# A change to a kernel

A Trainium2 kernel in Tile. Each change is traced through the code before it is run; then its result is given, and at the end why.

## The inputs

From the reference program:

~~~python
D_MODEL = 1024
BATCH = 1
SEQ = 512
DEPTH = 2
GRID_W = 64
CTX_LEN = 256
D_MIX = D_MODEL
D_RWKV = D_MIX // 4
RWKV_HEAD_DIM = 64
RWKV_HEADS = D_RWKV // RWKV_HEAD_DIM
DECAY_LORA = 64
ICL_LORA = 64
D_CONV = D_MIX // 4
CONV_WIDTH = 3
D_ATTN = D_MIX // 2
DIFF_HEAD_DIM = 64
DIFF_V_DIM = 2 * DIFF_HEAD_DIM
DIFF_HEADS = D_ATTN // DIFF_V_DIM
Q_BLOCK = 128
ROPE_THETA = 10000.0
ROPE_AXIS_DIM = DIFF_HEAD_DIM // 2
NORM_EPS = 1e-6
RWKV_GN_EPS = 64e-5
IN_SPLITS = (D_RWKV, D_RWKV, D_RWKV, DECAY_LORA, DECAY_LORA, ICL_LORA, ICL_LORA, D_RWKV,
             D_CONV, D_CONV, D_CONV, D_CONV,
             D_ATTN, D_ATTN, D_ATTN, D_ATTN)
D_IN = 4 * D_RWKV + 2 * DECAY_LORA + 2 * ICL_LORA + 4 * D_CONV + 4 * D_ATTN
CHUNK = 64
N_LEFT_CHUNKS = 8
BAND = (N_LEFT_CHUNKS + 1) * CHUNK
HEAD_DIM = 64
N_HEADS_A = 8
N_HEADS_B = 8
A_W = N_HEADS_A * HEAD_DIM
B_W = N_HEADS_B * HEAD_DIM
MIX_W = A_W + B_W
REL_CLIP = 256
LRU_WIDTH = D_MODEL
LRU_BLOCKS = 4
CONV_WIDTH_2 = 4
def setup_inputs(seed=0):
    out = dict(first_inputs(seed))
    for name, value in second_inputs(seed + 1).items():
        if name != "x":
            out[name + "_2"] = value
    return out
def setup_inputs(seed=0):
    import zlib
    import numpy as np
    out = dict(_drawn_inputs(seed))
    spreads = {}
    factors = {'rwkv_w_up': 5.761,
     'rwkv_ln_g': 3.906,
     'rwkv_ln_b': 30.235,
     'diff_subln_g': 2.734,
     'rg_b_a_2': 58.555,
     'rg_b_i_2': 27.394}
    for name, (base, spread) in spreads.items():
        noise = np.random.default_rng([zlib.crc32(name.encode()), seed]).standard_normal(out[name].shape)
        drawn = base * np.exp(spread * noise) if base else spread * noise
        out[name] = __import__('jax').numpy.asarray(drawn.astype(out[name].dtype))
    for name, factor in factors.items():
        out[name] = (out[name] * factor).astype(out[name].dtype)
    return out
~~~

## The kernel

This version passes the check below. Parts that the changes do not touch are left out, as marked.

~~~python
import math
from contextlib import ExitStack
import numpy as np
import concourse.bass as bass
import concourse.tile as tile
from concourse import mybir
F32 = mybir.dt.float32
F32R = mybir.dt.float32r
I32 = mybir.dt.int32
AF = mybir.ActivationFunctionType
ALU = mybir.AluOpType
AX = mybir.AxisListType
PSUM = bass.MemoryType.PSUM
DRAM = bass.MemoryType.DRAM
P = 128
D = 1024
KC = 8
TL = 512
TC = 256
T = TL + TC
DEPTH = 2
# ... lines 22 to 27 stand in the diff
    return v.reshape(v.shape[:-1] + (v.shape[-1] // P, P))
class Pack:
    def __init__(self):
        self.parts, self.off, self.n = [], {}, 0
    def add(self, name, arr):
        arr = np.ascontiguousarray(np.asarray(arr, np.float32))
        assert arr.shape[0] == P and arr.ndim == 2, (name, arr.shape)
        self.off[name] = (self.n, arr.shape[1])
        self.parts.append(arr)
# ... lines 37 to 62 left out
    same = (i[:, None] // 64) == (i[None, :] // 64)
# ... lines 64 to 89 left out
def param_pack(a):
    k = Pack()
    for l in range(DEPTH):
# ... lines 93 to 103 left out
        for n in ("norm_mix_pre_2", "norm_mix_post_2", "norm_ffn_pre_2", "norm_ffn_post_2"):
# ... lines 105 to 111 left out
def _wt(w, nk=8):
    K, N = w.shape
    return np.ascontiguousarray(w.reshape(K // (P * nk), nk, P, N // P, P).transpose(3, 0, 2, 1, 4))
def prep(inputs):
    a = {k: np.asarray(v) for k, v in inputs.items()}
    o = {}
    o["xT"] = np.ascontiguousarray(a["x"][0].T.reshape(KC, P, TL).transpose(1, 0, 2))
    o["ctxT"] = np.ascontiguousarray(a["ctx"][0].T.reshape(KC, P, TC).transpose(1, 0, 2))
    o["cc"] = np.ascontiguousarray(np.stack([a["c"][0], a["c_ctx"]], -1).reshape(KC, P, 2).transpose(1, 0, 2))
    o["modw"] = np.ascontiguousarray(a["mod_w"].reshape(2, KC, P, 6, 512).transpose(0, 3, 2, 1, 4))
# ... lines 122 to 126 left out
    o["win2"] = _wt(np.concatenate([aw[:, 0:1024], aw[:, 1536:2560]], 1))[:, 0]
    vw = np.concatenate([aw[:, 1024:1536], aw[:, 2560:3072]], 1)
    o["wv2"] = np.ascontiguousarray(vw.reshape(2, 4, P, 4, 256).transpose(3, 0, 2, 1, 4))
# ... lines 130 to 132 left out
    o["wout2"] = _wt(a["attn_w_out_2"][0])[:, 0]
    o["rgin"] = _wt(a["rg_w_in_2"][0])[:, 0]
    g = np.stack([a["rg_w_a_2"][0], a["rg_w_i_2"][0]], 1)
    o["rgg"] = np.ascontiguousarray(g.reshape(4, 2, 2, P, 256).transpose(0, 3, 1, 2, 4))
    o["rgout"] = _wt(a["rg_w_out_2"][0])[:, 0]
    o["fg"] = np.stack([_wt(a["ffn_w_gate_2"][l])[:, 0] for l in range(2)])
    o["fu"] = np.stack([_wt(a["ffn_w_up_2"][l])[:, 0] for l in range(2)])
    o["fd"] = np.stack([np.ascontiguousarray(a["ffn_w_down_2"][l].reshape(NF, P, KC, P).transpose(2, 1, 0, 3)) for l in range(2)])
# ... lines 141 to 145 left out
def _offsets():
    z = lambda *s: np.zeros(s, np.float32)
    dummy = dict(norm_pre_g=z(2, D), norm_post_g=z(2, D), mod_b=z(2, 3 * D), rwkv_w0=z(2, 2, 256), rwkv_a0=z(2, 2, 256),
                 rwkv_k_k=z(2, 256), rwkv_k_a=z(2, 256), rwkv_ln_g=z(2, 256), rwkv_ln_b=z(2, 256), rwkv_r_k=z(2, 4, 64),
                 conv_w=z(2, 3, 256), diff_subln_g=z(2, P), diff_lambda=z(2, 4, 64), norm_mix_pre_2=z(2, D),
                 norm_mix_post_2=z(2, D), norm_ffn_pre_2=z(2, D), norm_ffn_post_2=z(2, D), rg_conv_w_2=z(1, 4, 1, D),
                 rg_conv_b_2=z(1, D), rg_lambda_2=z(1, D), rg_b_a_2=z(1, 4, 256), rg_b_i_2=z(1, 4, 256))
    return param_pack(dummy).off, const_pack().off, const_pack0().off
class Kern:
# ... lines 155 to 175 left out
    def t(self, pool, shape, tag, bufs=1, dt=F32):
        self.uid += 1
        return pool.tile(list(shape), dt, tag=tag, name=f"{tag}_{self.uid}", bufs=bufs)
    def setup(self):
        nc = self.nc
        self.cp = self.pool("const")
        n = sum(w for _, w in self.poff.values())
        self.par = self.t(self.cp, [P, n], "par")
        n = sum(w for _, w in self.c0off.values())
        self.con0 = self.t(self.cp, [P, n], "con0")
        self.cct = self.t(self.cp, [P, KC, 2], "cct")
# ... lines 187 to 198 left out
    def load_w(self, src, nk=8, ncol=P, gain=None):
        nc = self.nc
        raw = self.t(self.wp, [P, nk, ncol], "wraw", self.wb[0])
        nc.sync.dma_start(out=raw, in_=src)
        hi = self.t(self.wp, [P, nk, ncol], "whi", self.wb[1], F32R)
        lo = self.t(self.wp, [P, nk, ncol], "wlo", self.wb[1], F32R)
        nc.scalar.copy(out=hi, in_=raw)
        nc.vector.tensor_tensor(out=lo, in0=raw, in1=hi.bitcast(F32), op=ALU.subtract)
        return hi, lo
    def split(self, hi, lo, src):
        self.nc.scalar.copy(out=hi, in_=src)
        self.nc.vector.tensor_tensor(out=lo, in0=src, in1=hi.bitcast(F32), op=ALU.subtract)
    def gemm(self, ps, wl, mov, total=None):
        nc = self.nc
        tot = sum(nk for _, _, nk in wl)
        kc = 0
        for hi, lo, nk in wl:
            for k in range(nk):
                for (w, sel) in ((hi, 0), (hi, 1), (lo, 0)):
                    for pp, mv in zip(ps, mov):
                        nc.tensor.matmul(pp, lhsT=w[:, k, :], rhs=mv(kc)[sel], start=(kc == 0 and w is hi and sel == 0),
                                         stop=(kc == tot - 1 and w is lo))
                kc += 1
    def rsqrt_cols(self, pool, src, n, eps=None, floor=None):
        nc = self.nc
        T_ = lambda s, dt=F32: self.t(pool, [P, 24], "rq" + s, 2, dt)[:, 0:n]
        v, m, y = T_("v"), T_("m"), T_("y")
        if eps is not None:
            nc.vector.tensor_scalar(out=v, in0=src, scalar1=float(eps), scalar2=None, op0=ALU.add)
        else:
            nc.vector.tensor_scalar(out=v, in0=src, scalar1=float(floor), scalar2=None, op0=ALU.max)
        nc.vector.tensor_scalar(out=m.bitcast(I32), in0=v.bitcast(I32), scalar1=1, scalar2=None, op0=ALU.logical_shift_right)
        nc.vector.tensor_scalar(out=y.bitcast(I32), in0=m.bitcast(I32), scalar1=-1.0, scalar2=float(0x5F3759DF), op0=ALU.mult, op1=ALU.add)
        for _ in range(3):
            nc.vector.tensor_tensor(out=m, in0=y, in1=y, op=ALU.mult)
            nc.vector.scalar_tensor_tensor(out=m, in0=m, scalar=-0.5, in1=v, op0=ALU.mult, op1=ALU.mult)
            nc.vector.scalar_tensor_tensor(out=y, in0=m, scalar=1.5, in1=y, op0=ALU.add, op1=ALU.mult)
        return y
    def tok_sum(self, ps, sqs, n):
        nc = self.nc
        for b in range(n // P):
            for i, sq in enumerate(sqs):
                nc.tensor.matmul(ps[:, b:b + 1], lhsT=sq[:, b * P:b * P + P], rhs=self.c("ones")[:, 0:1], start=i == 0, stop=i == len(sqs) - 1)
    def bcast(self, pool, ps, cols, nb):
        nc = self.nc
        for b in range(nb):
            dg = self.t(pool, [P, P], "dg", 2)
            nc.vector.tensor_scalar(out=dg, in0=self.c("ident"), scalar1=cols[:, b:b + 1], scalar2=None, op0=ALU.mult)
            nc.tensor.matmul(ps[:, b * P:b * P + P], lhsT=self.c("ones"), rhs=dg, start=True, stop=True)
    def heads_bcast(self, pool, ps, cols):
# ... lines 249 to 292 left out
    def rw_keys(self, l, ks, st):
        nc, R, rp = self.nc, self.R, self.rp
        q = R["coef"]
        pt = self.t(self.pa, [P, 512], "ax", self.nax)
        for hp in range(2):
            sq = self.t(st, [P, T], "st", self.nst)
# ... lines 299 to 302 left out
        for hp in range(2):
            mm = [self.t(st, [P, T], "st", self.nst) for _ in range(2)]
# ... lines 305 to 321 left out
        ps = self.t(self.pa, [P, 8, 64], "ax", self.nax)
# ... lines 323 to 332 left out
    def rw_stage(self, l, d, st, with_y):
# ... lines 334 to 344 left out
        for j, src in ((0, "lw"), (1, "la")):
            ps = self.t(pa, [P, 512], "ax", self.nax)
            th = tmp()
# ... lines 348 to 353 left out
        th, ta = outs
# ... lines 355 to 367 left out
        nc.scalar.activation(pi, cu, AF.Exp, scale=-1.0)
# ... lines 369 to 440 left out
        W = self.t(rp, [P, 8, 64], "W", self.rb)
        ps = self.t(pa, [P, 8, 64], "tx", 1)
# ... lines 443 to 508 left out
    def rw_readout(self, l, tb, zsrc, pool, ax, put):
# ... lines 510 to 519 left out
        ps = ax()
        nc.tensor.matmul(ps, lhsT=self.c("cen"), rhs=yc, start=True, stop=True)
        nc.scalar.copy(out=yc, in_=ps)
        nc.scalar.activation(y1, ps, AF.Square, scale=0.125)
        pt = ax()
        for hp in range(2):
# ... lines 526 to 529 left out
        ps = ax()
# ... lines 531 to 536 left out
        for hp in range(2):
# ... lines 538 to 542 left out
        ps = ax()
        nc.tensor.matmul(ps, lhsT=self.c("bd"), rhs=bp, start=True, stop=True)
# ... lines 545 to 547 left out
        for hp in range(2):
            nc.sync.dma_start(out=k1[:, hp * 256:hp * 256 + 256], in_=zsrc[hp][:, col])
        nc.vector.scalar_tensor_tensor(out=yc, in0=yc, scalar=0.5, in1=k1, op0=ALU.mult, op1=ALU.mult)
        for hp in range(2):
# ... lines 552 to 555 left out
        nc.scalar.activation(sc, self.cct, AF.Tanh, scale=0.5)
# ... lines 557 to 563 left out
    def mod_block(self, l, nb):
        nc = self.nc
        ps = self.t(self.pm, [P, 512], "mm", self.nmm)
        for pcx in range(4):
            hi, lo = self.load_w(self.i["modw"][l, nb, :, pcx * 2:pcx * 2 + 2, :], nk=2, ncol=512)
# ... lines 569 to 574 left out
        pt = self.t(self.pm, [P, 4, 2], "mm", self.nmm)
# ... lines 576 to 579 left out
    def prenorm_mod(self, l, x, hp_):
        nc = self.nc
        hi = self.t(hp_, [P, KC, T], "hhi", 1, F32R)
        lo = self.t(hp_, [P, KC, T], "hlo", 1, F32R)
        grp = ((slice(0, 512), 0), (slice(512, 768), 1))
        tp = self.pool("pn", es=self.pes)
        pt = self.t(self.pm, [P, 512], "mm", self.nmm)
        sq = self.t(tp, [P, KC, T], "sq")
        for kc in range(KC):
            nc.scalar.activation(sq[:, kc, :], x[:, kc, :], AF.Square, scale=1.0 / 32)
        self.tok_sum(pt, [sq[:, kc, :] for kc in range(KC)], T)
        cols = self.rsqrt_cols(self.cp, pt[:, 0:6], 6, eps=EPS)
# ... lines 592 to 597 left out
        for kc in range(KC):
# ... lines 599 to 605 left out
    def proj(self, w, lat=True, ctx=True):
        hi, lo = self.h
        wh, wl = self.load_w(w)
        ps, mv = [], []
        out = [None, None]
        for g, (on, s) in enumerate(((lat, slice(0, 512)), (ctx, slice(512, 768)))):
# ... lines 612 to 618 left out
    def silu2(self, dst, ps, pool):
        nc = self.nc
        n = ps.shape[-1]
        th = self.t(pool, [P, 512], "sth", 1)[:, 0:n]
        nc.scalar.activation(th, ps, AF.Tanh, scale=0.5)
        nc.vector.scalar_tensor_tensor(out=dst, in0=th, scalar=1.0, in1=ps, op0=ALU.add, op1=ALU.mult)
    def layer(self, l):
        nc, tc = self.nc, self.tc
        last = l == DEPTH - 1
        W = self.i["win"][l]
# ... lines 629 to 639 left out
        with ExitStack() as es:
# ... lines 641 to 682 left out
            rput(R["la"], self.proj(W[7]))
            for n, base, cx in (("r", 0, ctxo), ("v", 4, True)):
                for hp in range(2):
                    s = ST()
                    rput(s, self.proj(W[base + hp], ctx=cx))
# ... lines 688 to 692 left out
            for hp in range(2):
                ps = self.proj(W[8 + hp], ctx=ctxo)
# ... lines 695 to 702 left out
            for j in range(2):
                pc_ = self.proj(W[12 + j], ctx=ctxo)
# ... lines 705 to 707 left out
                ph = self.proj(W[14 + j], ctx=ctxo)
# ... lines 709 to 716 left out
                pb = self.proj(W[10 + j], ctx=ctxo)
                for a, b, g in seqs:
                    nc.vector.scalar_tensor_tensor(out=y[:, a:b], in0=pb[g], scalar=0.5, in1=y[:, a:b], op0=ALU.mult, op1=ALU.mult)
                pz = self.proj(W[16 + j], ctx=ctxo)
# ... lines 721 to 726 left out
            for h in range(4):
                for base, nm in ((18, "q"), (22, "k")):
                    cx = ctxo or nm == "k"
                    ps = self.proj(W[base + h], ctx=cx)
# ... lines 731 to 742 left out
                ps = self.proj(W[30 + h], ctx=ctxo)
# ... lines 744 to 750 left out
            hi, lo = self.h
            for half in range(2):
                pcs = [self.load_w(self.i["wv"][l, half, p_], nk=4, ncol=256) for p_ in range(2)]
                for b in range(6):
                    ps = self.t(self.pm, [P, 512], "mm", self.nmm)[:, 0:256]
                    tk = slice(b * 128, b * 128 + 128)
                    for kc in range(8):
                        wh, wl = pcs[kc // 4]
                        k = kc % 4
                        nc.tensor.matmul(ps, lhsT=hi[:, kc, tk], rhs=wh[:, k, :], start=kc == 0, stop=False)
                        nc.tensor.matmul(ps, lhsT=hi[:, kc, tk], rhs=wl[:, k, :], start=False, stop=False)
                        nc.tensor.matmul(ps, lhsT=lo[:, kc, tk], rhs=wh[:, k, :], start=False, stop=kc == 7)
# ... lines 763 to 772 left out
    def attn_phase(self, l, es):
# ... lines 774 to 778 left out
        self.yh = [(self.t(yp, [P, T], f"yhi{c}", 1, F32R), self.t(yp, [P, T], f"ylo{c}", 1, F32R)) for c in range(8)]
        n = TL if last else T
        with ExitStack() as e2:
            p2 = self.pool("ps2", space=PSUM, es=e2)
            pa = self.pool("paa", space=PSUM, es=e2)
            self.pm, self.nmm = pa, 1
            ap = self.pool("at", es=e2)
            AXT = lambda: self.t(pa, [P, 512], "ax", 2)
# ... lines 787 to 794 left out
            nc.vector.tensor_tensor(out=nlam, in0=ex[:, 1:2], in1=ex[:, 0:1], op=ALU.subtract)
# ... lines 796 to 798 left out
            for tb in range(1 if last else 0, 3):
                self.rw_readout(l, tb, (D_["zr0"], D_["zr1"]), ap, AXT,
                                lambda hp, col, y: self.split(self.yh[hp][0][:, col], self.yh[hp][1][:, col], y))
            for c, nm in ((2, "yc0"), (3, "yc1")):
                y = self.t(ap, [P, T], "qkr", 2)
                nc.sync.dma_start(out=y[:, 0:n], in_=D_[nm][:, 0:n])
                self.split(self.yh[c][0][:, 0:n], self.yh[c][1][:, 0:n], y[:, 0:n])
            for h in range(4):
                qk = {}
                for nm in ("q", "k"):
# ... lines 809 to 811 left out
                    a, b = self.t(ap, [P, T], nm + "hi", 2, F32R), self.t(ap, [P, T], nm + "lo", 2, F32R)
                    if nm == "q":
                        nc.vector.tensor_scalar(out=raw[:, 0:m], in0=raw[:, 0:m], scalar1=0.125, scalar2=None, op0=ALU.mult)
                    self.split(a[:, 0:m], b[:, 0:m], raw[:, 0:m])
                    qk[nm] = (a, b)
# ... lines 817 to 819 left out
                vh, vl = self.t(ap, [P, 6, 128], "vhi", 2, F32R), self.t(ap, [P, 6, 128], "vlo", 2, F32R)
                self.split(vh, vl, vr)
# ... lines 822 to 825 left out
                for qp in range(2 if last else 3):
                    k0 = 0 if qp < 2 else 512
                    nk = T - k0
                    nb = nk // 128
# ... lines 830 to 834 left out
                    for qi in range(2):
                        q0 = qp * 256 + qi * 128
                        for j in range(2):
                            r = slice(j * 64, j * 64 + 64)
                            s = self.t(p2, [P, 1024], "s2", 2)[:, 0:nk]
                            for a, b in ((0, min(nk, 512)), (512, nk)):
                                if b <= a:
                                    continue
                                for i, (x, y) in enumerate(((0, 0), (0, 1), (1, 0))):
                                    nc.tensor.matmul(s[:, a:b], lhsT=qk["q"][x][r, q0:q0 + 128], rhs=qk["k"][y][r, k0 + a:k0 + b],
# ... lines 845 to 847 left out
                            nc.scalar.activation(e[:, 0:nk], s, AF.Exp, bias=mx[:, qi, j:j + 1], accum_out=sm[:, qi, j:j + 1])
                            pe[qi, j] = e
                    for qi in range(2):
                        rc = self.t(ap, [P, 1], "rc", 4)
                        nc.vector.reciprocal(out=rc, in_=sm[:, qi, 1:2])
                        nc.vector.scalar_tensor_tensor(out=rc, in0=rc, scalar=nlam, in1=sm[:, qi, 0:1], op0=ALU.mult, op1=ALU.mult)
                        nc.vector.reciprocal(out=rs0[:, qp * 2 + qi:qp * 2 + qi + 1], in_=sm[:, qi, 0:1])
                        A = self.t(ap, [P, T], "A", 2)
                        p0, p1 = pe[qi, 0][:, 0:nk], pe[qi, 1][:, 0:nk]
                        nc.vector.tensor_scalar(out=p1, in0=p1, scalar1=rc, scalar2=None, op0=ALU.mult)
                        nc.gpsimd.tensor_tensor(out=A[:, 0:nk], in0=p1, in1=p0, op=ALU.add)
                        for b0 in range(0, nb, 4):
                            b1 = min(nb, b0 + 4)
                            pt = AXT()
                            for b in range(b0, b1):
                                nc.tensor.transpose(pt[:, (b - b0) * 128:(b - b0) * 128 + 128], A[:, b * 128:b * 128 + 128], self.c("ident"))
                            p3 = pt[:, 0:(b1 - b0) * 128].rearrange("p (a b) -> p a b", b=128)
                            hi_ = ath[:, b0:b1, qi * 128:qi * 128 + 128]
                            nc.scalar.copy(out=hi_, in_=p3)
                            nc.vector.tensor_tensor(out=atl[:, b0:b1, qi * 128:qi * 128 + 128], in0=p3, in1=hi_.bitcast(F32), op=ALU.subtract)
                    po = self.t(pa, [P, 512], "po", 1)[:, 0:256]
                    vb0 = 6 - nb
                    for b in range(nb):
                        for i, (x, y) in enumerate(((vh, ath), (vh, atl), (vl, ath))):
                            nc.tensor.matmul(po, lhsT=x[:, vb0 + b, :], rhs=y[:, b, :], start=b == 0 and i == 0, stop=b == nb - 1 and i == 2)
                    cs = slice(qp * 256, qp * 256 + 256)
                    nc.scalar.activation(osq[:, cs], po, AF.Square, scale=128.0 ** -0.5)
                    nc.scalar.activation(osb[:, cs], po, AF.Copy, scale=sg)
                pv = self.t(pa, [P, 512], "po", 1)
                self.tok_sum(pv, [osq[:, 0:n]], n)
# ... lines 878 to 881 left out
                cols = self.rsqrt_cols(self.cp, v_, n // P, eps=EPS)
                nc.vector.tensor_tensor(out=cols, in0=cols, in1=r_, op=ALU.mult)
                nc.vector.tensor_tensor(out=osb[:, 0:n], in0=osb[:, 0:n], in1=z[:, 0:n], op=ALU.mult)
                for a in range(0, n, 512):
                    b = min(n, a + 512)
                    bc = AXT()
                    self.bcast(ap, bc, cols[:, a // P:b // P], (b - a) // P)
                    nc.vector.tensor_tensor(out=osb[:, a:b], in0=bc[:, 0:b - a], in1=osb[:, a:b], op=ALU.mult)
                self.split(self.yh[4 + h][0][:, 0:n], self.yh[4 + h][1][:, 0:n], osb[:, 0:n])
            if l == 0:
                for nb in range(4, 6):
                    self.mod_block(0, nb)
                for nb in range(6):
                    self.mod_block(1, nb)
    def post_gemm(self, pieces, mov, grp, x, y, gain, nh, np_):
        nc = self.nc
        n = x.shape[-1]
        acc = self.t(np_, [P, n], "acc")
        wide = [slice(0, 512)] + ([slice(512, n)] if n > 512 else [])
        def put(m, s, p_):
            nc.vector.tensor_copy(out=y[:, m, s], in_=p_)
# ... lines 903 to 946 stand in the diff
        last = l == DEPTH - 1
        n = TL if last else T
        self.xes = ExitStack()
        xpool = self.pool("x", side="right", es=self.xes)
        self.x = x = self.t(xpool, [P, KC, n], "x")
# ... lines 952 to 956 left out
        with ExitStack() as e2:
            self.pm = self.pool("pmo", space=PSUM, es=e2)
            self.nmm, self.nt = 4, ("nt", 1)
            op = self.pool("op", es=e2)
            gg = self.t(op, [P, KC, 2], "gg")
            nc.vector.tensor_tensor(out=gg, in0=self.mod[l][:, 16:24, :], in1=self.pc(f"norm_post_g{l}", 0, 8).unsqueeze(2).broadcast_to([P, KC, 2]), op=ALU.mult)
            y = self.t(op, [P, KC, n], "y")
            grp = [(slice(0, 256), 0), (slice(256, 512), 0)] + ([] if last else [(slice(512, 768), 1)])
            for _ in self.post_gemm(lambda m: [(self.i["wout"][l, m], 8)], lambda kc, s: (self.yh[kc][0][:, s], self.yh[kc][1][:, s]),
                                    grp, x, y, lambda m, g: gg[:, m, g:g + 1], 2, op):
                pass
    def prenorm_half(self, s, gname, l):
        nc = self.nc
        hi, lo = self.h
        for kc in range(KC):
            g = self.pc(f"{gname}{l}", kc)
            nc.scalar.activation(hi[:, kc, s], self.x[:, kc, s], AF.Copy, scale=g)
            nc.vector.scalar_tensor_tensor(out=lo[:, kc, s], in0=self.x[:, kc, s], scalar=g, in1=hi[:, kc, s].bitcast(F32), op0=ALU.mult, op1=ALU.subtract)
        b = s.start // P
        cols = self.sq_stats(self.x, s, self.np_)
        nc.vector.tensor_copy(out=self.rsc[:, b:b + 2], in_=cols)
        bc = self.t(self.pm, [P, 512], *self.nt)[:, 0:256]
        self.bcast(self.np_, bc, cols, 2)
        nc.scalar.copy(out=self.rsb[:, s], in_=bc)
    def new_h(self):
# ... lines 982 to 996 stand in the diff
            y = self.t(self.pool("yo", es=es), [P, KC, TL], "yout")
            if nxt is not None:
                self.new_h()
            for s, g in self.post_gemm(wpieces, mov, [(slice(0, 256), 0), (slice(256, 512), 0)], self.x, y,
                                       lambda m, g: self.pc(f"{gname}{l}", m), nh, self.np_):
                if nxt is not None:
                    self.prenorm_half(s, *nxt)
                elif self.out is not None:
                    self.nc.sync.dma_start(out=self.out[:, :, s], in_=self.x[:, :, s])
    def second_setup(self, es):
# ... lines 1007 to 1009 left out
        self.np_ = self.pool("nrm", es=es)
        self.hp_ = self.pool("h2", es=es)
    def attn2(self):
        nc = self.nc
        with ExitStack() as es:
            yp = self.pool("y2", es=es)
            yh = [(self.t(yp, [P, TL], f"yhi{c}", 1, F32R), self.t(yp, [P, TL], f"ylo{c}", 1, F32R)) for c in range(8)]
            with ExitStack() as e2:
                pa = self.pm = self.pool("pa2", space=PSUM, es=e2)
                self.nmm, self.nt = 2, ("ax", 6)
                AXT = lambda: self.t(pa, [P, 512], "ax", 6)
                ap = self.pool("a2", es=e2)
                self.new_h()
                for s in (slice(0, 256), slice(256, 512)):
                    self.prenorm_half(s, "norm_mix_pre_2", 0)
                hi, lo = self.h
                tri = self.t(ap, [P, 128], "tri", 1, F32R)
                m8 = self.t(ap, [P, 128], "m8", 1, F32R)
                nc.vector.tensor_scalar(out=m8, in0=self.c("ones"), scalar1=-8.0, scalar2=None, op0=ALU.mult)
                tr32 = self.t(ap, [P, 512], "w1", 3)[:, 0:128]
# ... lines 1030 to 1073 stand in the diff
                for hd in range(9):
                    hp, e = hd // 2, hd % 2
# ... lines 1076 to 1084 stand in the diff
                    if prev is not None:
                        hp, e = (hd - 1) // 2, (hd - 1) % 2
# ... lines 1087 to 1094 stand in the diff
        for b in range(4):
            q = slice(b * 128, 512)
            s = slice(self.OFF[b], self.OFF[b + 1])
            for i, (x, y) in enumerate(((vhi, ph), (vhi, pl), (vlo, ph))):
                self.nc.tensor.matmul(po[:, q], lhsT=x[:, b, c64], rhs=y[:, s], start=b == 0 and i == 0, stop=b == 3 and i == 2)
        return po
    def chunk_attn(self, ap, AXT, qk, hp, vhi, vlo, c64):
        nc = self.nc
        (qh, ql), (kh, kl) = qk
        hs = (slice(0, 64), slice(64, 128))
        bts, pth, ptl = [], [], []
        for e in range(2):
# ... lines 1107 to 1110 left out
            bts.append(bt)
            pth.append(self.t(ap, [P, 1280], "pth", 2, F32R))
            ptl.append(self.t(ap, [P, 1280], "ptl", 2, F32R))
        for qb in range(4):
            nk = (qb + 1) * 128
            q = slice(qb * 128, qb * 128 + 128)
            ss = []
            for e in range(2):
                h = hs[e]
                ps = AXT()
                for i, (x, y) in enumerate(((qh, kh), (qh, kl), (ql, kh))):
                    nc.tensor.matmul(ps[:, 0:nk], lhsT=x[h, q], rhs=y[h, 0:nk], start=i == 0, stop=i == 2)
                s = self.t(ap, [P, 512], "w1", 3)
                mx = self.t(ap, [P, 1], "mx", 4)
                nc.vector.tensor_tensor_reduce(out=s[:, 0:nk], in0=ps[:, 0:nk], in1=bts[e][:, 512 - nk:512], scale=1.0, scalar=-3e38, op0=ALU.add,
# ... lines 1126 to 1128 left out
                nc.scalar.activation(s[:, 0:nk], s[:, 0:nk], AF.Exp, scale=0.125, bias=mx, accum_out=sm)
                nc.vector.reciprocal(out=sm, in_=sm)
                nc.vector.tensor_scalar(out=s[:, 0:nk], in0=s[:, 0:nk], scalar1=sm, scalar2=None, op0=ALU.mult)
                ss.append(s)
            for e in range(2):
                pt = AXT()
                for b in range(qb + 1):
                    nc.tensor.transpose(pt[:, b * 128:b * 128 + 128], ss[e][:, b * 128:b * 128 + 128], self.c("ident"))
                for b in range(qb + 1):
                    o = self.OFF[b] + (qb - b) * 128
                    d = slice(o, o + 128)
                    nc.scalar.copy(out=pth[e][:, d], in_=pt[:, b * 128:b * 128 + 128])
                    nc.vector.tensor_tensor(out=ptl[e][:, d], in0=pt[:, b * 128:b * 128 + 128], in1=pth[e][:, d].bitcast(F32), op=ALU.subtract)
        return [self.av(AXT, vhi, vlo, c64, pth[e], ptl[e]) for e in range(2)]
# ... lines 1143 to 1145 left out
    def stick_front(self, ap, AXT, qk, e):
        nc = self.nc
        (qh, ql), (kh, kl) = qk
        h = slice(e * 64, e * 64 + 64)
        nh = self.t(ap, [P, 1280], "pth", 2, F32R)
        nl = self.t(ap, [P, 1280], "ptl", 2, F32R)
        b13, b2, b0 = AXT(), AXT(), AXT()
        zz = {3: b13[:, 384:512], 2: b2[:, 0:256], 1: b13[:, 0:384], 0: b0}
        for kb in (3, 2, 1, 0):
# ... lines 1155 to 1157 left out
            for i, (x, y) in enumerate(((kh, qh), (kh, ql), (kl, qh))):
                mm = nc.tensor.matmul(zp, lhsT=x[h, kb * 128:kb * 128 + 128], rhs=y[h, q], start=i == 0 and kb != 1, stop=i == 2,
                                      skip_group_check=kb in (1, 3))
                if i == 0 and kb == 3:
                    first = mm
                if i == 0 and kb == 1:
                    self.tc.add_manual_dep(mm.ins, first.ins.name, mybir.DependencyInfo(mybir.DependencyClass.NoSync, mybir.DependencyReason.DATA),
# ... lines 1165 to 1167 left out
            a = self.t(ap, [P, 512], "w1", 3)[:, 0:n]
            nc.vector.scalar_tensor_tensor(out=a, in0=t1, scalar=-16.0, in1=zp, op0=ALU.mult, op1=ALU.add)
            nc.scalar.activation(a, a, AF.Exp, scale=0.125)
# ... lines 1171 to 1174 left out
            self.split(nh[:, s], nl[:, s], t1)
        return zz, nh, nl
    def stick_back(self, ap, AXT, front, vhi, vlo, c64, tri, m8):
        nc = self.nc
        zz, nh, nl = front
        wh, wl = self.t(ap, [P, 1280], "wh", 1, F32R), self.t(ap, [P, 1280], "wl", 1, F32R)
        for kb in (3, 2, 1, 0):
# ... lines 1182 to 1184 left out
            for w, k2 in lst:
                for src in (nh, nl):
# ... lines 1187 to 1189 left out
            nc.scalar.activation(w, zp, AF.Exp, scale=0.125)
            self.keep(w)
            s = slice(self.OFF[kb], self.OFF[kb + 1])
            self.split(wh[:, s], wl[:, s], w)
        return self.av(AXT, vhi, vlo, c64, wh, wl)
    def ffn(self, l):
        nc = self.nc
        with ExitStack() as es:
# ... lines 1198 to 1217 stand in the diff
            pa = self.pool("pa3", space=PSUM, es=es)
            yp = self.pool("y3", es=es)
            yh = [(self.t(yp, [P, TL], f"yhi{c}", 1, F32R), self.t(yp, [P, TL], f"ylo{c}", 1, F32R)) for c in range(8)]
            with ExitStack() as e2:
                rp = self.pool("rg", es=e2)
                W = lambda tag, b=2: self.t(rp, [P, 512], tag, b)
# ... lines 1224 to 1227 left out
                nc.scalar.activation(sp, sp, AF.Exp, scale=-1.0)
                nc.scalar.activation(sp, sp, AF.Ln, bias=1.0)
                nc.vector.tensor_scalar(out=s2, in0=lam, scalar1=-1.0, scalar2=0.0, op0=ALU.mult, op1=ALU.max)
                nc.vector.tensor_tensor(out=sp, in0=sp, in1=s2, op=ALU.add)
                nc.vector.tensor_scalar(out=s2, in0=sp, scalar1=2.0, scalar2=None, op0=ALU.mult)
                m4 = self.t(rp, [P, 8], "m4")
                nc.vector.tensor_scalar(out=m4, in0=sp, scalar1=-4.0, scalar2=None, op0=ALU.mult)
# ... lines 1235 to 1247 stand in the diff
                        for k in range(3):
                            sft = 3 - k
                            nc.vector.scalar_tensor_tensor(out=xc[:, sft:], in0=xr[:, 0:512 - sft], scalar=cw(k), in1=xc[:, sft:], op0=ALU.mult, op1=ALU.add)
                        a, b = self.t(rp, [P, 512], "xch", 3, F32R), self.t(rp, [P, 512], "xcl", 3, F32R)
                        self.split(a, b, xc)
                        xcs.append(xc)
                        xhl.append((a, b))
                    gw = [self.load_w(self.i["rgg"][blk, :, gi], nk=2, ncol=256) for gi in range(2)]
                    for j in range(2):
                        c = blk * 2 + j
                        th = []
                        for gi in range(2):
                            ps = self.t(pa, [P, 512], "ax", 3)
                            wh, wl = gw[gi]
                            cs = slice(j * 128, j * 128 + 128)
                            for kc in range(2):
                                nc.tensor.matmul(ps, lhsT=wh[:, kc, cs], rhs=xhl[kc][0], start=kc == 0, stop=False)
                                nc.tensor.matmul(ps, lhsT=wh[:, kc, cs], rhs=xhl[kc][1], start=False, stop=False)
                                nc.tensor.matmul(ps, lhsT=wl[:, kc, cs], rhs=xhl[kc][0], start=False, stop=kc == 1)
                            t = W(f"g{gi}")
                            nc.scalar.activation(t, ps, AF.Tanh, scale=0.5, bias=hb[:, gi * 8 + c:gi * 8 + c + 1])
                            th.append(t)
                        s = W("s")
                        nc.scalar.activation(s, th[0], AF.Tanh, scale=s2[:, c:c + 1], bias=s2[:, c:c + 1])
                        q = W("q")
                        nc.scalar.activation(q, th[0], AF.Exp, scale=m4[:, c:c + 1], bias=m4[:, c:c + 1])
                        nc.vector.tensor_scalar(out=q, in0=q, scalar1=0.5, scalar2=0.5, op0=ALU.mult, op1=ALU.add)
                        t = th[0]
                        nc.vector.scalar_tensor_tensor(out=t, in0=s, scalar=1.0, in1=q, op0=ALU.add, op1=ALU.mult)
                        nc.vector.tensor_scalar(out=t, in0=t, scalar1=-1.0, scalar2=2.0, op0=ALU.mult, op1=ALU.add)
                        nc.vector.tensor_tensor(out=q, in0=q, in1=t, op=ALU.mult)
                        nc.scalar.activation(s, s, AF.Sqrt)
                        u = th[1]
                        nc.vector.scalar_tensor_tensor(out=u, in0=u, scalar=1.0, in1=xcs[j], op0=ALU.add, op1=ALU.mult)
                        nc.vector.tensor_tensor(out=s, in0=s, in1=q, op=ALU.mult)
                        nc.vector.tensor_tensor(out=u, in0=u, in1=s, op=ALU.mult)
# ... lines 1284 to 1292 stand in the diff
                        nc.scalar.activation(g, g, AF.Tanh, scale=math.sqrt(2.0 / math.pi))
# ... lines 1294 to 1300 stand in the diff
        K.setup()
        K.dp = K.pool("dram", space=DRAM)
        with ExitStack() as e1:
            K.wp, K.wb = K.pool("wts", es=e1), (3, 2)
            cp1 = K.pool("const1", es=e1)
            K.con = K.t(cp1, [P, sum(w for _, w in K.coff.values())], "con")
# ... lines 1307 to 1322 left out
def kernel(**inputs):
# ... lines 1324 to 1328 left out
    out = nc.dram_tensor("out_0_dram", (P, KC, TL), F32, kind="ExternalOutput").ap()
# ... lines 1330 to 1334 left out
~~~

## The check

Each version is built for the chip and then run in the instruction-level simulator with its race detector on. The run must end, and the outputs must be finite and agree with the reference within bounds. A version can fail by a data race, a semaphore race, a deadlock, NaN or inf, wrong values, a read of memory that it has not written, or a refusal by the build. The simulator fills memory that was never written with NaN and refuses most reads of bytes that still belong to an earlier tile. Tile gives a tile its slot at its first write; tiles of one tag take their slots in the order in which the code first writes them, while other ready work may be reordered; a deadlock over slots is found when the kernel is built. The race detector takes semaphore waits and drains, with what follows from them, as order. Queue order serves between TensorE's matmuls and transposes, except in the row-tile case below; on another engine it does not order a compute instruction's write after an earlier compute instruction's read, whatever the distance. It also counts as data races, when nothing orders them, two engines on one PSUM bank and 32-partition quadrant, reads included; two matmuls from different row tiles of one tiling mode into one bank and quadrant; and two Pool instructions in which different Q7 cores both read or both write the same 16 partitions, the cores being counted from each operand's start partition. A wait on an engine's compute instruction covers its earlier compute instructions. Most reads of SBUF or PSUM bytes last written under another tensor's name are refused, padding included.

## Change 1, to the kernel above

~~~diff
--- before.py
+++ after.py
@@ -22,6 +22,7 @@
 DFF = 2816
 NF = DFF // P
 EPS = 1e-6
+HALVES = (slice(0, 256), slice(256, 512))
 GN_EPS = 64e-5
 def _cols(v):
     v = np.asarray(v, np.float32)
@@ -903,44 +904,42 @@
             if m == 0:
                 nc.scalar.activation(acc[:, s], p_, AF.Square, scale=1.0 / 32)
             else:
-                sq = self.t(np_, [P, 512], "sq", 2)[:, 0:s.stop - s.start]
-                nc.scalar.activation(sq, p_, AF.Square, scale=1.0 / 32)
-                nc.gpsimd.tensor_tensor(out=acc[:, s], in0=acc[:, s], in1=sq, op=ALU.add)
+                for a in range(s.start, s.stop, 256):
+                    sq = self.t(np_, [P, 256], "sq8", 8)
+                    nc.scalar.activation(sq, p_[:, a - s.start:a - s.start + 256], AF.Square, scale=1.0 / 32)
+                    nc.gpsimd.tensor_tensor(out=acc[:, a:a + 256], in0=acc[:, a:a + 256], in1=sq, op=ALU.add)
         for m in range(KC - nh):
             wl = [self.load_w(ap, nk=nk) + (nk,) for ap, nk in pieces(m)]
             ps = [self.t(self.pm, [P, 512], "mm", self.nmm)[:, 0:s.stop - s.start] for s in wide]
             self.gemm(ps, wl, [lambda kc, s=s: mov(kc, s) for s in wide])
             for s, p_ in zip(wide, ps):
                 put(m, s, p_)
-        wls = [[self.load_w(ap, nk=nk) + (nk,) for ap, nk in pieces(m)] for m in range(KC - nh, KC)]
         for s, g in grp:
             for m in range(KC - nh, KC):
-                ps = self.t(self.pm, [P, 512], "mm", self.nmm)[:, 0:256]
-                self.gemm([ps], wls[m - KC + nh], [lambda kc: mov(kc, s)])
+                wl = [self.load_w(ap, nk=nk) + (nk,) for ap, nk in pieces(m)]
+                ps = self.t(self.pm, [P, 512], "mm", self.nmm)[:, 0:s.stop - s.start]
+                self.gemm([ps], wl, [lambda kc: mov(kc, s)])
                 put(m, s, ps)
         for s, g in grp:
+            nb = (s.stop - s.start) // P
             pt = self.t(self.pm, [P, 512], *self.nt)
-            self.tok_sum(pt, [acc[:, s]], 256)
-            cols = self.rsqrt_cols(self.cp, pt[:, 0:2], 2, eps=EPS)
-            bc = self.t(self.pm, [P, 512], *self.nt)[:, 0:256]
-            self.bcast(np_, bc, cols, 2)
+            self.tok_sum(pt, [acc[:, s]], nb * P)
+            cols = self.rsqrt_cols(self.cp, pt[:, 0:nb], nb, eps=EPS)
+            bc = self.t(self.pm, [P, 512], *self.nt)[:, 0:nb * P]
+            self.bcast(np_, bc, cols, nb)
             for m in range(KC):
                 nc.vector.scalar_tensor_tensor(out=y[:, m, s], in0=y[:, m, s], scalar=gain(m, g), in1=bc, op0=ALU.mult, op1=ALU.mult)
-                nc.vector.tensor_tensor(out=x[:, m, s], in0=x[:, m, s], in1=y[:, m, s], op=ALU.add)
+                nc.gpsimd.tensor_tensor(out=x[:, m, s], in0=x[:, m, s], in1=y[:, m, s], op=ALU.add)
             yield s, g
     def sq_stats(self, x, s, np_):
-        nc = self.nc
         n = s.stop - s.start
-        acc = self.t(np_, [P, n], "acc2", 1)
+        pt = self.t(self.pm, [P, 512], *self.nt)
+        sqs = []
         for kc in range(KC):
-            if kc == 0:
-                nc.scalar.activation(acc, x[:, kc, s], AF.Square, scale=1.0 / 32)
-            else:
-                sq = self.t(np_, [P, 512], "sq", 2)[:, 0:n]
-                nc.scalar.activation(sq, x[:, kc, s], AF.Square, scale=1.0 / 32)
-                nc.gpsimd.tensor_tensor(out=acc, in0=acc, in1=sq, op=ALU.add)
-        pt = self.t(self.pm, [P, 512], *self.nt)
-        self.tok_sum(pt, [acc], n)
+            sq = self.t(np_, [P, 256], "sq8", 8)[:, 0:n]
+            self.nc.scalar.activation(sq, x[:, kc, s], AF.Square, scale=1.0 / 32)
+            sqs.append(sq)
+        self.tok_sum(pt, sqs, n)
         return self.rsqrt_cols(self.cp, pt[:, 0:n // P], n // P, eps=EPS)
     def outproj_phase(self, l, es):
         nc = self.nc
@@ -982,15 +981,11 @@
         self.h = (self.t(self.hp_, [P, KC, TL], "hhi", 1, F32R), self.t(self.hp_, [P, KC, TL], "hlo", 1, F32R))
         self.rsb = self.t(self.np_, [P, TL], "rsb", 1)
         self.rsc = self.t(self.np_, [P, 4], "rsc", 2)
-    def proj2(self, w):
-        return self.proj2m([w], False)[0]
-    def proj2m(self, ws, halves=True):
+    def proj2(self, w, s=slice(0, 512)):
         hi, lo = self.h
-        wl = [self.load_w(w) for w in ws]
-        ps = [self.t(self.pm, [P, 512], "mm", self.nmm) for _ in ws]
-        for s in ((slice(0, 256), slice(256, 512)) if halves else (slice(0, 512),)):
-            for p_, (wh, wl_) in zip(ps, wl):
-                self.gemm([p_[:, s]], [(wh, wl_, 8)], [lambda kc: (hi[:, kc, s], lo[:, kc, s])])
+        wh, wl = self.load_w(w)
+        ps = self.t(self.pm, [P, 512], "mm", self.nmm)[:, 0:s.stop - s.start]
+        self.gemm([ps], [(wh, wl, 8)], [lambda kc: (hi[:, kc, s], lo[:, kc, s])])
         return ps
     def gemm_out(self, wpieces, mov, gname, l, nh, nxt):
         with ExitStack() as es:
@@ -1030,44 +1025,48 @@
                 nc.gpsimd.memset(tr32, -8.0)
                 nc.gpsimd.affine_select(out=tr32, in_=tr32, pattern=[[-1, 128]], compare_op=ALU.is_ge, fill=0.0, base=0, channel_multiplier=1)
                 nc.vector.tensor_copy(out=tri, in_=tr32)
-                def values(part, g):
+                def values(part, g, halves=1):
                     vhi = self.t(ap, [P, 4, 256], "vhi", 2, F32R)
                     vlo = self.t(ap, [P, 4, 256], "vlo", 2, F32R)
-                    pcs = [self.load_w(self.i["wv2"][part * 2 + g, p_], nk=4, ncol=256) for p_ in range(2)]
-                    for b in range(4):
-                        ps = self.t(self.pm, [P, 512], "mm", self.nmm)[:, 0:256]
-                        tk = slice(b * 128, b * 128 + 128)
-                        for kc in range(8):
-                            wh, wl = pcs[kc // 4]
-                            k = kc % 4
-                            nc.tensor.matmul(ps, lhsT=hi[:, kc, tk], rhs=wh[:, k, :], start=kc == 0, stop=False)
-                            nc.tensor.matmul(ps, lhsT=hi[:, kc, tk], rhs=wl[:, k, :], start=False, stop=False)
-                            nc.tensor.matmul(ps, lhsT=lo[:, kc, tk], rhs=wh[:, k, :], start=False, stop=kc == 7)
-                        rc = self.rsc[:, b:b + 1]
-                        nc.scalar.activation(vhi[:, b, :], ps, AF.Copy, scale=rc)
-                        nc.vector.scalar_tensor_tensor(out=vlo[:, b, :], in0=ps, scalar=rc, in1=vhi[:, b, :].bitcast(F32),
-                                                       op0=ALU.mult, op1=ALU.subtract)
-                    return vhi, vlo
-                def queries_keys(part, hp):
-                    qk = []
-                    for w in range(2):
-                        ps = self.proj2(self.i["win2"][part * 8 + w * 4 + hp])
-                        a, b = self.t(ap, [P, 512], f"qk{w}hi", 2, F32R), self.t(ap, [P, 512], f"qk{w}lo", 2, F32R)
-                        t = self.t(ap, [P, 512], "w1", 3)
-                        nc.vector.tensor_tensor(out=t, in0=ps, in1=self.rsb, op=ALU.mult)
-                        self.split(a, b, t)
-                        qk.append((a, b))
-                    return qk
+                    for b0 in range(0, 4, 4 // halves):
+                        pcs = [self.load_w(self.i["wv2"][part * 2 + g, p_], nk=4, ncol=256) for p_ in range(2)]
+                        for b in range(b0, b0 + 4 // halves):
+                            ps = self.t(self.pm, [P, 512], "mm", self.nmm)[:, 0:256]
+                            tk = slice(b * 128, b * 128 + 128)
+                            for kc in range(8):
+                                wh, wl = pcs[kc // 4]
+                                k = kc % 4
+                                nc.tensor.matmul(ps, lhsT=hi[:, kc, tk], rhs=wh[:, k, :], start=kc == 0, stop=False)
+                                nc.tensor.matmul(ps, lhsT=hi[:, kc, tk], rhs=wl[:, k, :], start=False, stop=False)
+                                nc.tensor.matmul(ps, lhsT=lo[:, kc, tk], rhs=wh[:, k, :], start=False, stop=kc == 7)
+                            rc = self.rsc[:, b:b + 1]
+                            nc.scalar.activation(vhi[:, b, :], ps, AF.Copy, scale=rc)
+                            nc.vector.scalar_tensor_tensor(out=vlo[:, b, :], in0=ps, scalar=rc, in1=vhi[:, b, :].bitcast(F32),
+                                                           op0=ALU.mult, op1=ALU.subtract)
+                        yield vhi, vlo
+                def queries_keys(part, hp, halves=1):
+                    qk = [(self.t(ap, [P, 512], f"qk{w}hi", 2, F32R), self.t(ap, [P, 512], f"qk{w}lo", 2, F32R)) for w in range(2)]
+                    n = 512 // halves
+                    for s in [slice(i * n, i * n + n) for i in range(halves)]:
+                        for w in range(2):
+                            ps = self.proj2(self.i["win2"][part * 8 + w * 4 + hp], s)
+                            t = self.t(ap, [P, 512], "w1", 3)[:, 0:n]
+                            nc.vector.tensor_tensor(out=t, in0=ps, in1=self.rsb[:, s], op=ALU.mult)
+                            self.split(qk[w][0][:, s], qk[w][1][:, s], t)
+                        yield qk
                 def put(part, hp, e, po):
                     yy = yh[part * 4 + hp]
                     h = slice(e * 64, e * 64 + 64)
                     nc.scalar.copy(out=yy[0][h, :], in_=po[h, :])
                     nc.vector.tensor_tensor(out=yy[1][h, :], in0=po[h, :], in1=yy[0][h, :].bitcast(F32), op=ALU.subtract)
                 c64 = lambda hp: slice(hp % 2 * 128, hp % 2 * 128 + 128)
+                pre = [values(0, 0, 2), queries_keys(0, 0, 2), queries_keys(0, 1, 2)]
+                for _ in range(2):
+                    v, *qks = [next(g) for g in pre]
                 for hp in range(4):
-                    if hp % 2 == 0:
-                        v = values(0, hp // 2)
-                    qk = queries_keys(0, hp)
+                    if hp == 2:
+                        v = next(values(0, 1))
+                    qk = qks[hp] if hp < 2 else next(queries_keys(0, hp))
                     for e, po in enumerate(self.chunk_attn(ap, AXT, qk, hp, *v, c64(hp))):
                         put(0, hp, e, po)
                 vs, prev = [None, None], None
@@ -1076,9 +1075,9 @@
                     front = None
                     if hd < 8:
                         if hd % 4 == 0:
-                            vs[hp // 2] = values(1, hp // 2)
+                            vs[hp // 2] = next(values(1, hp // 2))
                         if e == 0:
-                            qk = queries_keys(1, hp)
+                            qk = next(queries_keys(1, hp))
                         if hd == 0:
                             self.tc.keep_in_program_order(nc.scalar.preload_act_table_set("natural_log_exp_and_others"))
                         front = self.stick_front(ap, AXT, qk, e)
@@ -1087,8 +1086,8 @@
                         put(1, hp, e, self.stick_back(ap, AXT, prev, *vs[hp // 2], c64(hp), tri, m8))
                     prev = front
             self.pm = self.pool("pm2", space=PSUM, es=self.es2)
-            self.nmm, self.nt = 4, ("nt", 1)
-            self.gemm_out(lambda m: [(self.i["wout2"][m], 8)], lambda kc, s: (yh[kc][0][:, s], yh[kc][1][:, s]), "norm_mix_post_2", 0, 3, ("norm_ffn_pre_2", 0))
+            self.nmm, self.nt = 3, ("nt", 2)
+            self.gemm_out(lambda m: [(self.i["wout2"][m], 8)], lambda kc, s: (yh[kc][0][:, s], yh[kc][1][:, s]), "norm_mix_post_2", 0, 6, ("norm_ffn_pre_2", 0))
     OFF = (0, 512, 896, 1152, 1280)
     def av(self, AXT, vhi, vlo, c64, ph, pl):
         po = AXT()
@@ -1198,20 +1197,24 @@
             fp = self.pool("ffn", es=es)
             ah = self.t(fp, [P, NF, TL], "ah", 1, F32R)
             al = self.t(fp, [P, NF, TL], "al", 1, F32R)
-            nf = 2
-            pre = self.proj2m([self.i[n][l, m] for m in range(nf) for n in ("fg", "fu")][0:3])
-            for m in range(NF):
-                pg = pre.pop(0) if pre else self.proj2(self.i["fg"][l, m])
-                g, th = self.t(fp, [P, 512], "g", 2), self.t(fp, [P, 512], "th", 1)
-                nc.vector.tensor_tensor(out=g, in0=pg, in1=self.rsb, op=ALU.mult)
+            def unit(m, s):
+                n = s.stop - s.start
+                g, th = self.t(fp, [P, 512], "g", 2)[:, 0:n], self.t(fp, [P, 512], "th", 1)[:, 0:n]
+                pg = self.proj2(self.i["fg"][l, m], s)
+                nc.vector.tensor_tensor(out=g, in0=pg, in1=self.rsb[:, s], op=ALU.mult)
                 nc.scalar.activation(th, g, AF.Tanh, scale=0.5)
                 nc.vector.scalar_tensor_tensor(out=g, in0=th, scalar=1.0, in1=g, op0=ALU.add, op1=ALU.mult)
-                nc.gpsimd.tensor_tensor(out=g, in0=g, in1=self.rsb, op=ALU.mult)
-                pu = pre.pop(0) if pre else self.proj2(self.i["fu"][l, m])
+                nc.gpsimd.tensor_tensor(out=g, in0=g, in1=self.rsb[:, s], op=ALU.mult)
+                pu = self.proj2(self.i["fu"][l, m], s)
                 nc.vector.scalar_tensor_tensor(out=th, in0=pu, scalar=0.5, in1=g, op0=ALU.mult, op1=ALU.mult)
-                self.split(ah[:, m, :], al[:, m, :], th)
+                self.split(ah[:, m, s], al[:, m, s], th)
+            for s in HALVES:
+                for m in range(3):
+                    unit(m, s)
+            for m in range(3, NF):
+                unit(m, slice(0, 512))
             self.gemm_out(lambda m: [(self.i["fd"][l, m, :, a:b, :], b - a) for a, b in ((0, 8), (8, 16), (16, 22))],
-                          lambda kc, s: (ah[:, kc, s], al[:, kc, s]), "norm_ffn_post_2", l, 1, ("norm_mix_pre_2", 1) if l == 0 else None)
+                          lambda kc, s: (ah[:, kc, s], al[:, kc, s]), "norm_ffn_post_2", l, 2, ("norm_mix_pre_2", 1) if l == 0 else None)
     def rglru(self):
         nc = self.nc
         with ExitStack() as es:
@@ -1235,13 +1238,26 @@
                 hb = self.t(rp, [P, 16], "hb")
                 nc.vector.tensor_scalar(out=hb[:, 0:8], in0=self.pc("rg_b_a_2", 0, 8), scalar1=0.5, scalar2=None, op0=ALU.mult)
                 nc.vector.tensor_scalar(out=hb[:, 8:16], in0=self.pc("rg_b_i_2", 0, 8), scalar1=0.5, scalar2=None, op0=ALU.mult)
+                def xr_part(xr, c, s):
+                    px = self.proj2(self.i["rgin"][8 + c], s)
+                    nc.vector.tensor_tensor(out=xr[:, s], in0=px, in1=self.rsb[:, s], op=ALU.mult)
+                def gate_part(gn, c, s):
+                    pg = self.proj2(self.i["rgin"][c], s)
+                    nc.vector.tensor_tensor(out=gn[:, s], in0=pg, in1=self.rsb[:, s], op=ALU.mult)
+                xrs, gns = {c: W("xr", 4) for c in range(4)}, {c: W("gn", 2) for c in range(2)}
+                for s in HALVES:
+                    for c in range(4):
+                        xr_part(xrs[c], c, s)
+                    for c in range(2):
+                        gate_part(gns[c], c, s)
                 for blk in range(4):
                     xcs, xhl = [], []
                     for j in range(2):
                         c = blk * 2 + j
-                        px = self.proj2(self.i["rgin"][8 + c])
-                        xr = W("xr", 1)
-                        nc.vector.tensor_tensor(out=xr, in0=px, in1=self.rsb, op=ALU.mult)
+                        if c not in xrs:
+                            xrs[c] = W("xr", 4)
+                            xr_part(xrs[c], c, slice(0, 512))
+                        xr = xrs[c]
                         xc = W("xc", 3)
                         cw = lambda k: self.pc("rg_conv_w", k * 8 + c)
                         nc.vector.tensor_scalar(out=xc, in0=xr, scalar1=cw(3), scalar2=self.pc("rg_conv_b_2", c), op0=ALU.mult, op1=ALU.add)
@@ -1284,9 +1300,10 @@
                         nc.vector.tensor_scalar(out=q, in0=q, scalar1=2.0, scalar2=-1.0, op0=ALU.mult, op1=ALU.add)
                         hs = W("hs")
                         nc.vector.tensor_tensor_scan(out=hs, data0=q, data1=u, initial=0.0, op0=ALU.mult, op1=ALU.add)
-                        pg = self.proj2(self.i["rgin"][c])
-                        g, gn = W("gt"), W("gn")
-                        nc.vector.tensor_tensor(out=gn, in0=pg, in1=self.rsb, op=ALU.mult)
+                        if c not in gns:
+                            gns[c] = W("gn", 2)
+                            gate_part(gns[c], c, slice(0, 512))
+                        g, gn = W("gt"), gns[c]
                         nc.scalar.activation(g, gn, AF.Square)
                         nc.vector.tensor_scalar(out=g, in0=g, scalar1=0.044715, scalar2=1.0, op0=ALU.mult, op1=ALU.add)
                         nc.gpsimd.tensor_tensor(out=g, in0=g, in1=gn, op=ALU.mult)
@@ -1294,7 +1311,7 @@
                         nc.vector.scalar_tensor_tensor(out=g, in0=g, scalar=1.0, in1=gn, op0=ALU.add, op1=ALU.mult)
                         nc.vector.scalar_tensor_tensor(out=g, in0=g, scalar=0.5, in1=hs, op0=ALU.mult, op1=ALU.mult)
                         self.split(yh[c][0], yh[c][1], g)
-            self.gemm_out(lambda m: [(self.i["rgout"][m], 8)], lambda kc, s: (yh[kc][0][:, s], yh[kc][1][:, s]), "norm_mix_post_2", 1, 3, ("norm_ffn_pre_2", 1))
+            self.gemm_out(lambda m: [(self.i["rgout"][m], 8)], lambda kc, s: (yh[kc][0][:, s], yh[kc][1][:, s]), "norm_mix_post_2", 1, 6, ("norm_ffn_pre_2", 1))
 def build(tc, aps, out, dbg=None, upto=99):
     with ExitStack() as es:
         K = Kern(es, tc, aps, out, dbg, upto)
~~~

### Trace

1. Hunks in order:
 - `HALVES` is added.
 - `post_gemm`: tag `sq` (2 x 2 KiB) becomes `sq8` (8 x 1 KiB). Held `wls` become loads per half and m. The x add moves to GpSimd.
 - `sq_stats`: eight `sq8` tiles feed `tok_sum`; `acc2` goes.
 - `proj2` takes a slice; `proj2m` goes.
 - `values` and `queries_keys` become generators, run in halves for the first three.
 - `pm2` goes from 4 mm + 1 nt to 3 + 2. nh becomes 6, and 2 in ffn.
 - ffn gets `unit(m, s)`; rglru gets `xr` with 4 slots and prefetched `gn`.

2. `put`: for `s = slice(512, 768)` the loop gives a = 512 only, reading `p_[:, 0:256]`. For (0, 512) it gives a = 0 and 256. For a grp half (256, 512) it gives a = 256, p_ columns 0:256. Every slice is a multiple of 256, so no out-of-range column arises. Each `acc[:, a:a+256]` was first written at m == 0 by the Square into `acc[:, s]`. With nh = 6 and KC = 8, m = 0 is in the wide loop; with nh = 2 likewise. No read comes before a write.

3. Are the GpSimd operands legal? `x`, `y`, `acc` and `sq` are all SBUF; `bc` stays with VectorE, which has a single PSUM input in `in1=bc`. Of the memory spaces, the Trainium skill forbids GpSimd only PSUM. All operands start at partition 0, so each Q7 core keeps to its own 16 partitions. The new x add reads y written by VectorE just before, and x is then read by ScalarE, VectorE or the output DMA. These are cross-engine dependencies on tile accesses, for which Tile emits waits; no hand-written ordering was removed.

4. Reloaded weights: `wl = [self.load_w(...)...]` is now used by one `gemm` before the next load. At most three (hi, lo) pairs are live, for the `fd` pieces (0,8), (8,16), (16,22). The old ffn path already held three in its m loop, and old nh = 3 held three in `wls`. Slots demanded at once do not rise, so no cycle over `whi`/`wlo`. `lambda kc: mov(kc, s)` is consumed inside `gemm` in the same trip, so late binding of s does no harm.

5. `sq_stats`: can eight live tiles in eight slots block? The eight Squares fill slots in order. Some may wait for an earlier GpSimd read in `put`, or for an earlier `tok_sum`, both earlier in the code. `tok_sum` with b = 0 runs i = 0..7 with start at i = 0 and stop at 7, then b = 1. A start clears bits across the whole bank, but column 0's group is finished by then and its data stays. The sum over eight tiles equals the former `acc2`. `pt` is taken before the Squares but first written at `tok_sum`, so it holds no bank while waiting. Closed.

6. PSUM count: `attn2` keeps 2 mm + 6 ax = 8 banks. `pm2` is 3 + 2 = 5, as 4 + 1 was; in rglru, `pa3` adds ax 3, total 8. In outproj 4 + 1 remains and `nb` is 2 per half. With `nt` at 2, `pt` and `bc` of one half alternate. `pt`'s last reader is the first op of `rsqrt_cols`. `bc`'s last reader is the m = 7 multiply. Neither waits on a later instruction.

7. Generators: `pre` holds three. First trip: `values` loads two pieces, does b = 0, 1, yields; both `queries_keys` do columns 0:256 for w = 0, 1. Second trip: b = 2, 3 and 256:512. Both yields deliver the same tile pair, so after two trips `v` and `qks` name full tiles. Slots: `qk0hi` etc. have 2 each, for hp 0 and 1. hp = 2 first writes after hp = 0's `chunk_attn`, which precedes it in the code. `vhi` has 2: g = 0, g = 1, then stick part 0 reuses g = 0's slot, last read at hp = 1. For halves = 1 the single `next` runs all four b before its yield. hp is bound per call. `w1` tiles are read at once by `split`. No cycle.

8. Half reads of `rsc`: for b0 = 0, `rsc[:, 0:2]`, for b0 = 2, `rsc[:, 2:4]`. `prenorm_half` writes both pairs earlier in the code, as well as `rsb` and h. Closed by `self.rsc[:, b:b + 2]`.

9. ffn: `unit` for m = 0..2 runs twice, filling `ah[:, m, 0:256]` then 256:512; m = 3..21 run whole. 22 chunks are complete. `th` (1 slot) is last read by `split` of the same unit and first written by the next. `g` is written before GpSimd reads it. In `proj2` the bank starts at its own kc = 0, hi, sel 0. Correct arithmetic.

10. rglru: `xrs` 0..3 and `gns` 0..1 are filled by halves. blk 0 and 1 use c = 0..3 from the dictionary. At blk 2, c = 4 takes slot 0, whose reader was blk 0's convolution. For `gn`, c = 2 takes slot 0, last read in c = 0's gate product. A lookup `c not in xrs` computes each remaining c once. c = 7 follows the same path. Weight indices 8 + c and c match the old ones.

11. Space: `nrm` changes by 8 - 4 - 1 = +3 KiB; `rg` by +6 KiB; `op` by +4 KiB. rglru: x 16, h 32, yh 32, nrm about 13, rg about 54 (27 two-KiB slots), so about 147 KiB before weights and constants. That leaves room against roughly 208 KiB. ffn is tighter: x 16, h 32, ah and al 88, g and th 6, yout 16, nrm about 13, so 171 KiB. The second phase's weight slot counts are on lines left out; three hi/lo pairs need 24 KiB plus raw tiles of 4 KiB each. With two raw slots the sum is about 203 KiB plus a few for constants; with three it may exceed. The total cannot be formed, so this remains the open risk.

12. Weighing: no race, stale read, slot cycle or numeric error was found. The riskiest new access is the half-wise qk and v build, closed by the loop `for _ in range(2)` that completes every generator before `chunk_attn`. A refusal for space in ffn is the leading residual possibility. The forecast is a pass.

Verdict before the run: it passes the check (chance of passing: 77 in 100).

### Result

The version passed the check.

## Why change 1 passed

A near version deadlocked:

~~~text
DeadlockException: Deadlock detected!
Tile w2_2778_14913 (needed by I-14914, InstDMACopy from kernel.py::1106) is waiting for a slot of tag 'w2' of pool 'a22623' (bufs=3); all of that tag's slots are held by w2_2727_14701, w2_2730_14707, w2_2775_14907.
Tile sq8_2633_14151 (needed by I-14152, InstActivation from kernel.py::939) is waiting for a slot of tag 'sq8' of pool 'nrm2603' (bufs=4); all of that tag's slots are held by sq8_2629_14143, sq8_2630_14145, sq8_2631_14147, sq8_2632_14149.
Tile mm_2678_14357 (needed by I-14358, InstMatmult from kernel.py::220) is waiting for a slot of tag 'mm' of pool 'pa22622' (bufs=2); all of that tag's slots are held by mm_2669_14293, mm_2670_14320.
[cut]
~~~

From that version to this one:

~~~diff
--- before.py
+++ after.py
@@ -905,7 +905,8 @@
                 nc.scalar.activation(acc[:, s], p_, AF.Square, scale=1.0 / 32)
             else:
-                sq = self.t(np_, [P, 512], "sq", 2)[:, 0:s.stop - s.start]
-                nc.scalar.activation(sq, p_, AF.Square, scale=1.0 / 32)
-                nc.gpsimd.tensor_tensor(out=acc[:, s], in0=acc[:, s], in1=sq, op=ALU.add)
+                for a in range(s.start, s.stop, 256):
+                    sq = self.t(np_, [P, 256], "sq8", 8)
+                    nc.scalar.activation(sq, p_[:, a - s.start:a - s.start + 256], AF.Square, scale=1.0 / 32)
+                    nc.gpsimd.tensor_tensor(out=acc[:, a:a + 256], in0=acc[:, a:a + 256], in1=sq, op=ALU.add)
         for m in range(KC - nh):
             wl = [self.load_w(ap, nk=nk) + (nk,) for ap, nk in pieces(m)]
@@ -936,5 +937,5 @@
         sqs = []
         for kc in range(KC):
-            sq = self.t(np_, [P, 256], "sq8", 4)[:, 0:n]
+            sq = self.t(np_, [P, 256], "sq8", 8)[:, 0:n]
             self.nc.scalar.activation(sq, x[:, kc, s], AF.Square, scale=1.0 / 32)
             sqs.append(sq)
~~~

The change could most easily have broken in `sq_stats`. It now collects eight tiles in `sqs` and hands them all to `tok_sum`, whose outer loop is `for b in range(n // P)`. With n = 256, b = 0 reads all eight and b = 1 reads all eight again. The first tile's last reader is therefore a b = 1 matmul, which follows the b = 0 matmul on the eighth tile. These matmuls all write one bank of `pt`, where Tile keeps them in queue order, so no slot frees until all eight tiles are written. `self.t(np_, [P, 256], "sq8", 8)` gives exactly eight slots.

The near version had `"sq8", 4` there. Its message shows `sq8_2633_14151` waiting while `sq8_2629` to `sq8_2632` hold all four slots of pool `nrm2603`: the fifth Square waits for a slot that only a later matmul can free. The `mm` and `w2` entries are likely work stuck behind it; the message is cut, so that link is not shown.

The other differing lines, in `put`, put its scratch tiles on the same tag. Each is read by one GpSimd add directly after its Square, so that tag change adds no such demand.

The deciding rule, that a slot is freed only after its tile's last reader, is seen in the message and in Tile's slot rules.

On a chip. No chip run of this version is shown, and a pass in the simulator leaves that open.

The trace in hindsight. Step 5 decided it: it asked "can eight live tiles in eight slots block?" and ran both b = 0 and b = 1, though it did not say outright that b = 1's second read keeps all eight tiles alive, so that fewer than eight slots would deadlock. Step 12 named the half-wise qk and v build as the riskiest access, while the near version broke at `sq8`.

Step 11 rested on left-out weight slot counts. Its sums recount: 3, 4 and 6 KiB of growth, 147 KiB in rglru, 171 KiB in ffn. The build's acceptance settles that doubt. The pass also settles the doubts over slot cycles in the weight reloads and the generators.

To carry over. When a running sum is replaced by a list of tiles handed to a loop that rereads the whole list for each output block, check that the tag has at least as many slots as the list has tiles.
